# A change to a kernel

A Trainium2 kernel in Tile. Each change is traced through the code before it is run; then its result is given, and at the end why.

## The inputs

From the reference program:

~~~python
D_MODEL = 1024
BATCH = 1
SEQ = 512
DEPTH = 1
SSD_EXPAND = 2
D_INNER = SSD_EXPAND * D_MODEL
SSD_HEAD_DIM = 64
SSD_HEADS = D_INNER // SSD_HEAD_DIM
SSD_GROUPS = 4
SSD_HEADS_PER_GROUP = SSD_HEADS // SSD_GROUPS
D_STATE = 128
D_CONV = 5
SSD_CHUNK = 128
CONV_DIM = D_INNER + 2 * SSD_GROUPS * D_STATE
NORM_EPS = 1e-5
ATTN_HEAD_DIM = 64
DIL_PATTERNS = ((128, 1), (512, 4), (2048, 16))
N_PATTERNS = len(DIL_PATTERNS)
HEADS_PER_PATTERN = 4
ATTN_HEADS = N_PATTERNS * HEADS_PER_PATTERN
ATTN_WIDTH = ATTN_HEADS * ATTN_HEAD_DIM
ATTN_OUT_WIDTH = HEADS_PER_PATTERN * ATTN_HEAD_DIM
D_FF = 4 * D_MODEL
N_BRANCHES = 2
IN_SPLITS = (D_INNER, CONV_DIM, SSD_HEADS, SSD_HEADS, ATTN_WIDTH, ATTN_WIDTH, ATTN_WIDTH, N_BRANCHES * D_MODEL)
IN_COLS = sum(IN_SPLITS)
kernel_name = "hybrid_ssd_dilated_attn_gated_deepnorm"
_drawn_inputs = setup_inputs
def setup_inputs(seed: int = 0) -> dict:
    key = jax.random.key(seed)
    ks = jax.random.split(key, 24)
    beta = (8.0 * DEPTH) ** -0.25
    nrm = lambda k, shape: jax.random.normal(k, shape, dtype=jnp.float32)
    def dt_bias(k):
        dt = jnp.exp(jax.random.uniform(k, (SSD_HEADS,), minval=math.log(1e-3), maxval=math.log(1e-1)))
        return dt + jnp.log(-jnp.expm1(-dt))
    return {
        "x": nrm(ks[0], (BATCH, SEQ, D_MODEL)),
        "w_in": nrm(ks[1], (D_MODEL, IN_COLS)) * D_MODEL ** -0.5,
        "b_gate": 0.02 * nrm(ks[2], (N_BRANCHES * D_MODEL,)),
        "conv_w": nrm(ks[3], (D_CONV, CONV_DIM)) * D_CONV ** -0.5,
        "conv_b": 0.02 * nrm(ks[4], (CONV_DIM,)),
        "dt_bias_f": dt_bias(ks[5]),
        "dt_bias_b": dt_bias(ks[6]),
        "a_log_f": jnp.log(jax.random.uniform(ks[7], (SSD_HEADS,), minval=1.0, maxval=16.0)),
        "a_log_b": jnp.log(jax.random.uniform(ks[8], (SSD_HEADS,), minval=1.0, maxval=16.0)),
        "d_skip": 1.0 + 0.1 * nrm(ks[9], (SSD_HEADS,)),
        "ssd_norm_w": 1.0 + 0.1 * nrm(ks[10], (D_INNER,)),
        "w_proj_ssd": nrm(ks[11], (D_INNER, D_MODEL)) * D_INNER ** -0.5 * beta,
        "w_proj_attn": nrm(ks[12], (ATTN_OUT_WIDTH, D_MODEL)) * ATTN_OUT_WIDTH ** -0.5 * beta,
        "w_out": nrm(ks[13], (D_MODEL, D_MODEL)) * D_MODEL ** -0.5 * beta,
        "ln1_g": 1.0 + 0.1 * nrm(ks[14], (D_MODEL,)),
        "ln1_b": 0.02 * nrm(ks[15], (D_MODEL,)),
        "w_up": nrm(ks[16], (D_MODEL, D_FF)) * D_MODEL ** -0.5 * beta,
        "w_down": nrm(ks[17], (D_FF, D_MODEL)) * D_FF ** -0.5 * beta,
        "ln2_g": 1.0 + 0.1 * nrm(ks[18], (D_MODEL,)),
        "ln2_b": 0.02 * nrm(ks[19], (D_MODEL,)),
    }
def setup_inputs(seed=0):
    import zlib
    import numpy as np
    out = dict(_drawn_inputs(seed))
    spreads = {}
    factors = {'b_gate': 8.0,
     'conv_b': 8.0,
     'd_skip': 6.31,
     'ssd_norm_w': 3.61,
     'ln1_b': 2.86,
     'ln2_b': 2.859}
    for name, (base, spread) in spreads.items():
        noise = np.random.default_rng([zlib.crc32(name.encode()), seed]).standard_normal(out[name].shape)
        drawn = base * np.exp(spread * noise) if base else spread * noise
        out[name] = __import__('jax').numpy.asarray(drawn.astype(out[name].dtype))
    for name, factor in factors.items():
        out[name] = (out[name] * factor).astype(out[name].dtype)
    return out
~~~

## The kernel

This version passes the check below. Parts that the changes do not touch are left out, as marked.

~~~python
import math
from contextlib import ExitStack
import numpy as np
import concourse.bass as bass
import concourse.tile as tile
from concourse import mybir
from concourse._compat import with_exitstack
F32 = mybir.dt.float32
F32R = mybir.dt.float32r
AF = mybir.ActivationFunctionType
ALU = mybir.AluOpType
AX = mybir.AxisListType
P = 128
S = 512
D = 1024
KT = D // P
NCH = S // P
HEADS = 32
GROUPS = 4
HD = 64
EPS = 1e-5
ALPHA = 2.0 ** 0.25
NEG = -1e30
NU = 2
UP_ORDER = [range(8), [4, 5, 6, 7, 0, 1, 2, 3]]
DN_ORDER = [6, 7, 4, 5]
QT = 1.36
CS = 3
WARM = 9
PRIO = 100
TAIL = 4
VC = 416
QT = 1.36
QUOTA = [4, 4, 5, 15]
V_CW, V_CB, V_BG, V_DSK, V_NW = 0, 120, 144, 160, 176
def f32(ap):
    return ap.bitcast(F32)
@with_exitstack
def hybrid_layer_kernel(ctx: ExitStack, tc: tile.TileContext, t: dict, out: bass.AP):
    nc = tc.nc
    act, dve, pool, pe, dma = nc.scalar, nc.vector, nc.gpsimd, nc.tensor, nc.sync
    const = ctx.enter_context(tc.tile_pool(name="const", bufs=1))
    wp = ctx.enter_context(tc.tile_pool(name="wp", bufs=2))
    dram = ctx.enter_context(tc.tile_pool(name="dram", bufs=1, space=bass.MemoryType.DRAM))
    ident = const.tile([P, P], F32, name="ident")
    epsv = const.tile([P, 32], F32, name="epsv")
    pool.memset(epsv[:, 0:1], 4.0 * EPS)
    pool.memset(epsv[:, 1:2], EPS)
    dr_acr = dram.tile([64, S], F32, name="dr_acr")
    dr_ear = dram.tile([64, S], F32, name="dr_ear")
    dr_qk = dram.tile([12, P, S], F32, name="dr_qk")
    dr_v = dram.tile([S, 768], F32, name="dr_v")
    dr_gate = dram.tile([16, P, S], F32, name="dr_gate")
    dr_st = dram.tile([S, 8], F32, name="dr_st")
    dr_w0 = dram.tile([S, 4], F32, name="dr_w0")
    fillers = [("q", j) for j in range(6)] + [("k", j) for j in range(6)] + [("g", j) for j in range(16)]
    def col_tile(kind, j):
        base = {"z": 0, "x": 16, "B": 32, "C": 36, "q": 40, "k": 46, "g": 52}[kind]
        return t["w_in"][base + j]
    class Stream:
        def __init__(self):
            self.srcs, self.raw, self.hl, self.n, self.end = [], {}, {}, 0, None
        def add(self, ap, width=1024, hold=None):
            self.srcs.append((ap, width, hold))
        def load(self, i):
            if i < len(self.srcs) and i not in self.raw and (self.end is None or i < self.end):
                ap, width, hold = self.srcs[i]
                r = wp.tile([P, 1024], F32, name=f"wraw{i}", tag="wraw", bufs=3)
                self.raw[i] = r
                if i > 1:
                    dma.dma_start(r[:, :width], ap)
                else:
                    act.dma_start(r[:, :512], ap[:, :512])
        def load_rest(self, i):
            dma.dma_start(self.raw[i][:, 512:], self.srcs[i][0][:, 512:])
        def prep(self, i):
            if i < len(self.srcs) and i not in self.hl and (self.end is None or i < self.end):
# ... lines 78 to 82 left out
                if hold:
                    h = held[hold[0]].tile([P, 1024], F32R, name=f"wh{i}", tag=f"h{hold[1]}", bufs=1)
                    l = held[hold[0]].tile([P, 1024], F32R, name=f"wl{i}", tag=f"l{hold[1]}", bufs=1)
                else:
                    h = wp.tile([P, 1024], F32R, name=f"wh{i}", tag="wh", bufs=2)
                    l = wp.tile([P, 1024], F32R, name=f"wl{i}", tag="wl", bufs=2)
                with tc.high_priority(PRIO):
                    a = act.copy(h[:, :width], r[:, :width])
                    v = dve.tensor_sub(l[:, :width], r[:, :width], f32(h[:, :width]))
# ... lines 92 to 95 left out
        def halves(self, i):
            h = wp.tile([P, 1024], F32R, name=f"wh{i}", tag="wh", bufs=2)
            l = wp.tile([P, 1024], F32R, name=f"wl{i}", tag="wl", bufs=2)
            self.hl[i] = (h, l)
            return h, l, self.raw[i]
        def get(self, ahead=1):
            i = self.n
            self.n += 1
            self.prep(i)
            for j in range(i, i + 4):
                self.load(j)
            for j in range(i + 1, i + 1 + ahead):
                self.prep(j)
            return self.hl.pop(i)
    held = {}
    ws = Stream()
    pinned = {}
    def pin(key, ins):
        if key in pinned:
            tc.add_manual_dep(ins.ins, pinned[key], mybir.DependencyInfo(mybir.DependencyClass.NoSync, mybir.DependencyReason.DATA), reason="order")
        pinned[key] = ins.ins.name
        return ins
    def on_act(fn, *args, **kw):
        with tc.high_priority(PRIO):
            return pin("a", fn(*args, **kw))
    def on_dve(fn, *args, **kw):
        with tc.high_priority(PRIO):
            return pin("v", fn(*args, **kw))
    def quarters(ps, wh, wl, rs, late="w", first=True, last=True):
# ... lines 125 to 136 left out
    def mm3(ps, ls, rs, first=True, last=True, check=True):
        n = len(ls)
        for i, ((lh, ll), (rh, rl)) in enumerate(zip(ls, rs)):
            pe.matmul(ps, lh, rh, start=(first and i == 0), stop=False, skip_group_check=not check)
            pe.matmul(ps, lh, rl, start=False, stop=False, skip_group_check=not check)
            ins = pe.matmul(ps, ll, rh, start=False, stop=(last and i == n - 1), skip_group_check=not check)
        return ins
    edge = ctx.enter_context(tc.tile_pool(name="edge", bufs=1, side="right"))
    edge.tile([P, 56], F32, name="edge")
    vq_ctx = ExitStack()
    vq = vq_ctx.enter_context(tc.tile_pool(name="vq", bufs=1, side="right"))
    ps_ctx = ExitStack()
    psp = ps_ctx.enter_context(tc.tile_pool(name="psp", bufs=2, space=bass.MemoryType.PSUM))
    def ps_tile(tag, name, bufs):
        return psp.tile([P, 512], F32, name=name, tag=tag, bufs=bufs)
    pa = ExitStack()
    cp = pa.enter_context(tc.tile_pool(name="cp", bufs=1))
    tri = cp.tile([P, 5, P], F32, name="tri")
    vec = cp.tile([P, 192], F32, name="vec")
    dtv = cp.tile([P, P], F32, name="dtv", tag="dtv", bufs=1)
    t_le, t_ge, t_gt, t_lt, ones = (tri[:, i, :] for i in range(5))
    xp = pa.enter_context(tc.tile_pool(name="xp", bufs=1))
    se = pa.enter_context(tc.tile_pool(name="se", bufs=2))
    class Work:
        late = None
        def tile(self, shape, dt, name, tag, bufs):
            home = se if tag in ("sq", "x", "acc", "B", "C") else self.late
            return home.tile(shape, dt, name=name, tag=tag, bufs=bufs)
# ... lines 165 to 168 left out
    for g in range(GROUPS):
# ... lines 170 to 178 left out
        while light or conv:
            if light and (not conv or (na - len(light)) * (nb + 1) <= (nb - len(conv) + 1) * (na - 1)):
                seq.append(light.pop(0))
            else:
                seq.append(conv.pop(0))
        mix.append(seq)
    for k, j in plan0 + mix[0] + mix[1] + mix[2] + mix[3]:
        ws.add(col_tile(k, j))
    xh = [xp.tile([P, S], F32R, name=f"xh{k}") for k in range(KT)]
    xl = [xp.tile([P, S], F32R, name=f"xl{k}") for k in range(KT)]
    xs_hl = list(zip(xh, xl))
    warm = sp.tile([P, S], mybir.dt.bfloat16, name="warm", tag="sq", bufs=2)
    dve.memset(warm, 0.0)
    ps_w = ps_tile("tp", "ps_warm", 3)
    for _ in range(WARM):
        pe.matmul(ps_w, warm[:, :P], warm, start=True, stop=True)
    xr = vq.tile([P, KT, S], F32, name="xr")
# ... lines 196 to 206 left out
    for i, c in ((0, 0), (0, 1), (1, 1), (1, 0)):
        wvq[i, c] = vq.tile([P, 4, VC], F32, name=f"wv{i}{c}")
# ... lines 209 to 214 left out
    tok = cp.tile([P, NCH, P], F32, name="tok")
    acr = cp.tile([P, NCH, 64], F32, name="acr")
    wdec = cp.tile([P, NCH, 64], F32, name="wdec")
    etot = cp.tile([P, NCH, 64], F32, name="etot")
    def first_tiles():
        FH, SH = slice(0, 512), slice(512, 1024)
        bh, bl, br = ws.halves(0)
        ch_, cl, cr = ws.halves(1)
        def x_sub(k):
            on_dve(dve.tensor_sub, xl[k], xr[:, k, :], f32(xh[k]))
        def low(l, r, h, cs):
            on_dve(dve.tensor_sub, l[:, cs], r[:, cs], f32(h[:, cs]))
# ... lines 227 to 239 left out
        for k in range(4, KT):
            on_act(act.copy, xh[k], xr[:, k, :])
            x_sub(k)
            if k == 4:
                low(cl, cr, ch_, SH)
        two = [(kind, ps_tile("mm", f"ps_{kind}0", 3), ws.get(0)) for kind in "BC"]
        steps = [(0, xh, 0), (0, xl, 0)]
        for k in range(1, KT):
            steps += [(0, xh, k), (1, xh, k - 1), (0, xl, k)]
        steps.append((1, xh, KT - 1))
        for n, (wx, xx, k) in enumerate(steps):
            for kind, ps, w in two:
                pe.matmul(ps, w[wx][:, k * P:(k + 1) * P], xx[k], start=(n == 0), stop=(n == len(steps) - 1))
        return two
    def v_dt_stage(two):
        LO, HI = slice(0, 256), slice(256, 512)
# ... lines 256 to 266 left out
        def w_high(p):
            h = vq.tile([P, 4, VC], F32R, name=f"vh{p}", tag="vh", bufs=2)
            l = vq.tile([P, 4, VC], F32R, name=f"vl{p}", tag="vl", bufs=2)
            wops[p] = h, l
            on_act(act.copy, h, w_of[p])
        def w_low(p):
            h, l = wops[p]
            on_dve(dve.tensor_sub, l, w_of[p], f32(h))
        def a_high(p):
            sa = aops[p] = vq.tile([P, 2, 4, 256], F32R, name=f"vs{p}", tag="vs", bufs=3)
            on_act(act.copy, sa[:, 0], a_of[p])
        def a_low(p):
            sa = aops[p]
            on_dve(dve.tensor_sub, sa[:, 1], a_of[p], f32(sa[:, 0]))
        def product(p):
# ... lines 282 to 298 left out
            vo[p] = vq.tile([P, 2, VC], F32, name=f"vo{p}", tag="vo", bufs=3)
        def save(p, q):
            name, row, col, sign = outs[p]
            on_act(act.activation, vo[p][:, q, :], chain[name][q][:, :VC], AF.Copy, scale=sign)
            if q:
                n = min(768, (col + 1) * VC) - col * VC
                dst = dr_v[row * 256:(row + 1) * 256, col * VC:col * VC + n].rearrange("(q p) n -> p q n", p=P)
                if p in (6, 7, 2):
                    pool.dma_start(dst, vo[p][:, :, :n], accum_op=ALU.add)
                else:
                    dma.dma_start(dst, vo[p][:, :, :n])
        def dt_add(p):
            row = outs[p][1]
            part = xb[:, row * 2:row * 2 + 2, :]
            other = part if p in (6, 7) else dtv[:, 0:64].unsqueeze(1).to_broadcast([P, 2, 64])
            on_dve(dve.tensor_add, part, vo[p][:, :, VC - 64:], other)
        def conv_part(kind, ps, ci):
            dst = sp.tile([P, S], F32, name=f"{kind}0", tag=kind, bufs=8 if kind == "x" else 2)
            fm[kind, 0] = dst
            acc = sp.tile([P, S], F32, name=f"acc{ci}", tag="acc", bufs=2)
            w = lambda k: vec[:, V_CW + ci * 5 + k:V_CW + ci * 5 + k + 1]
            def start():
                on_act(act.activation, acc, ps, AF.Identity, bias=vec[:, V_CB + ci:V_CB + ci + 1], scale=w(2))
            def taps(lo, hi):
                for k, (o0, o1, i0, i1) in ((0, (2, S, 0, S - 2)), (1, (1, S, 0, S - 1)), (3, (0, S - 1, 1, S)), (4, (0, S - 2, 2, S)))[lo:hi]:
                    on_dve(dve.scalar_tensor_tensor, acc[:, o0:o1], ps[:, i0:i1], w(k), acc[:, o0:o1], op0=ALU.mult, op1=ALU.add)
            def tanh():
                on_act(act.activation, dst, acc, AF.Tanh)
            def end():
                on_dve(dve.scalar_tensor_tensor, dst, dst, 1.0, acc, op0=ALU.add, op1=ALU.mult)
            return start, taps, tanh, end
        x0 = vq.tile([P, 2, 4, 256], F32R, name="vs0", tag="vs", bufs=3)
# ... lines 331 to 334 left out
        ws.hl[2] = x0h, x0l
        wx = ws.get(0)
        ps_x0 = ps_tile("mm", "ps_x0", 3)
        for _ in quarters(ps_x0, *wx, xs_hl):
            pass
        (b_start, b_taps, b_tanh, b_end), (c_start, c_taps, c_tanh, c_end) = [conv_part(kind, ps, 16 if kind == "B" else 20) for kind, ps, w in two]
        w_high(1)
# ... lines 342 to 423 left out
    def cumsum_stage():
# ... lines 425 to 442 left out
        rows = sp.tile([64, S], F32, name="rows", tag="xw", bufs=1)
        act.copy(rows, pr[:64, :])
        dma.dma_start(dr_acr, rows)
        erows = sp.tile([64, S], F32, name="erows", tag="xwh", bufs=2)
# ... lines 447 to 449 left out
    def conv_silu(ps, ci, dst):
        w = lambda k: vec[:, V_CW + ci * 5 + k:V_CW + ci * 5 + k + 1]
        acc = sp.tile([P, S], F32, name=f"acc{ci}", tag="acc", bufs=2)
        act.activation(acc, ps, AF.Identity, bias=vec[:, V_CB + ci:V_CB + ci + 1], scale=w(2))
        for k, (o0, o1, i0, i1) in ((0, (2, S, 0, S - 2)), (1, (1, S, 0, S - 1)), (3, (0, S - 1, 1, S)), (4, (0, S - 2, 2, S))):
            dve.scalar_tensor_tensor(acc[:, o0:o1], ps[:, i0:i1], w(k), acc[:, o0:o1], op0=ALU.mult, op1=ALU.add)
        act.activation(dst, acc, AF.Tanh)
        dve.scalar_tensor_tensor(dst, dst, 1.0, acc, op0=ALU.add, op1=ALU.mult)
    def tile_task(kind, j):
        wh, wl = ws.get()
        ps = ps_tile("mm", f"ps_{kind}{j}", 3)
        yield from quarters(ps, wh, wl, xs_hl)
        evict(kind, j, ps)
        yield QT
    def evict(kind, j, ps):
        if kind == "x":
            dst = sp.tile([P, S], F32, name=f"x{j}", tag="x", bufs=8)
            conv_silu(ps, j, dst)
            fm["x", j] = dst
        elif kind in "BC":
            dst = sp.tile([P, S], F32, name=f"{kind}{j}", tag=kind, bufs=2)
# ... lines 471 to 476 left out
        elif kind == "g":
            st = xp.tile([P, S], F32, name=f"g{j}", tag="stage", bufs=2)
            act.activation(st, ps, AF.Tanh, scale=0.5, bias=vec[:, V_BG + j:V_BG + j + 1])
            dma.dma_start(dr_gate[j], st)
        else:
            st = xp.tile([P, S], F32, name=f"{kind}{j}", tag="stage", bufs=2)
# ... lines 483 to 489 left out
    def bg(seq):
        for k, j in seq:
            yield from tile_task(k, j)
# ... lines 493 to 497 left out
    def square_split(g):
        sqh = sp.tile([P, S], F32R, name=f"sqh{g}", tag="xw", bufs=1)
        sql = sp.tile([P, S], F32R, name=f"sql{g}", tag="G2", bufs=1)
        act.copy(sqh, tail[g])
        dve.tensor_sub(sql, tail[g], f32(sqh))
        if not onesr:
            onesr.append(cp.tile([P, P], F32R, name="onesr", tag="dtv", bufs=1))
            act.copy(onesr[0], ones)
        sq_hl[g] = sqh, sql
    def norm(g):
        ps = ps_tile("tp", f"ps_ms{g}", 3)
        for i, sq in enumerate(sq_hl.pop(g)):
            pe.matmul(ps, onesr[0], sq, start=(i == 0), stop=(i == 1))
        rr = sp.tile([P, S], F32, name=f"rr{g}", tag="sq", bufs=2)
        act.activation(rr, ps, AF.Ln, bias=epsv[:, 0:1], scale=1.0 / 512.0)
        act.activation(rr, rr, AF.Exp, scale=-0.5)
        for j in range(4 * g, 4 * g + 4):
            dve.scalar_tensor_tensor(ys[j], ys[j], vec[:, V_NW + j:V_NW + j + 1], rr, op0=ALU.mult, op1=ALU.mult)
    def y_out(ys_):
        pys = []
        for n, (g, pr, xt, ms, sqs) in enumerate(ys_):
            py = ps_tile(*(("y", f"ps_y{4 * g + pr}", 2) if n < 2 else ("tp", f"ps_y{4 * g + pr}", 3)))
            for c in range(NCH):
                for hh in range(2):
                    hs = slice((pr * 2 + hh) * HD, (pr * 2 + hh + 1) * HD)
                    pe.matmul(py[hh * HD:(hh + 1) * HD, ch(c)], xt[c][:, hs], ms[hh][:, ch(c)], start=True, stop=True)
            pys.append(py)
        for (g, pr, xt, ms, sqs), py in zip(ys_, pys):
            j = 4 * g + pr
            dve.tensor_add(fm["x", j], fm["x", j], py)
    def gate(ys_):
        for g, pr, xt, ms, sqs in ys_:
            j = 4 * g + pr
            dve.tensor_mul(ys[j], ys[j], fm["x", j])
            sq = sp.tile([P, S], F32, name=f"sq{j}", tag="sq", bufs=2)
            act.activation(sq, ys[j], AF.Square)
            if pr:
                dve.tensor_add(sq, sq, sqs[-1])
            sqs.append(sq)
            tail[g] = sq
    late = [None]
    rows_of, be_of = {}, {}
    def load_rows(h):
        if h < HEADS:
            for d in range(2):
                rows_of[h, d] = sp.tile([P, S], F32, name=f"bc{h}_{d}", tag="bc", bufs=4)
                dma.dma_start(rows_of[h, d], dr_acr[d * 32 + h:d * 32 + h + 1, :].to_broadcast([P, S]))
    def load_be(j):
        if j < 16:
            be_of[j] = sp.tile([P, 2, S], F32, name=f"be{j}", tag="be", bufs=2)
            for hh in range(2):
                dma.dma_start(be_of[j][hh * HD:(hh + 1) * HD], dr_ear.rearrange("(d h) s -> h d s", d=2)[2 * j + hh:2 * j + hh + 1].to_broadcast([HD, 2, S]))
    def ssd(g):
        xs = [fm["x", 4 * g + j] for j in range(4)]
        B, C = fm["B", g], fm["C", g]
# ... lines 553 to 555 left out
        bth = sp.tile([P, S], F32R, name=f"bth{g}", tag="bth", bufs=1)
        btl = sp.tile([P, S], F32R, name=f"btl{g}", tag="btl", bufs=1)
# ... lines 558 to 563 left out
        for i, m in enumerate((t_le, t_ge)):
            cbm = sp.tile([P, NCH, P], F32, name=f"cb{i}_{g}", tag=f"cb{i}", bufs=1)
            dve.tensor_mul(cbm, ps.rearrange("p (c l) -> p c l", c=NCH), m.unsqueeze(1).to_broadcast([P, NCH, P]))
            cb.append(cbm)
        yield 3.0 if g else 10.0
        if late[0]:
# ... lines 570 to 572 left out
        for c0 in range(0, NCH, 2):
# ... lines 574 to 577 left out
            for ps, c in zip(pss, (c0, c0 + 1)):
                xtok = sp.tile([P, S], F32, name=f"xt{g}_{c}", tag="xt", bufs=4)
                act.copy(xtok, ps)
                xt.append(xtok)
            yield 2.0
        bc = lambda ap: ap.unsqueeze(2).to_broadcast([P, 8, HD])
# ... lines 584 to 586 left out
        def weigh(i, d, c):
            hs = slice(d * 32 + g * 8, d * 32 + g * 8 + 8)
            xw = sp.tile([P, S], F32, name=f"xw{g}_{d}_{c}", tag="xw", bufs=1)
            dve.tensor_mul(h3(xw), h3(xt[c]), bc(wdec[:, c, hs]))
            xwh = sp.tile([P, S], F32R, name=f"xwh{g}_{d}_{c}", tag="xwh", bufs=2)
            xwl = sp.tile([P, S], F32R, name=f"xwl{g}_{d}_{c}", tag="xwl", bufs=2)
            ins = act.copy(xwh, xw)
            dve.tensor_sub(xwl, xw, f32(xwh))
            xws.append((xwh, xwl))
            return ins
        weigh(*steps[0])
        ready = late[0]
        for n, (i, d, c) in enumerate(steps):
# ... lines 600 to 606 left out
            pv = sp.tile([P, S], F32, name=f"pv{g}_{d}_{nx}", tag="pv", bufs=6)
            if i == 0:
                act.copy(pv, ps)
            else:
                pool.tensor_mul(h3(pv), h3(prev[d, c]), bc(etot[:, c, hs]))
                with tc.high_priority(PRIO):
                    dve.tensor_add(pv, pv, ps)
            prev[d, nx] = pv
# ... lines 615 to 621 left out
        def head(pr, hh):
            h = g * 8 + pr * 2 + hh
            bf, bb = rows_of.pop((h, 0)), rows_of.pop((h, 1))
            U = sp.tile([P, S], F32, name=f"U{h}", tag="U", bufs=2)
            tag, bufs = (("G1", 4), ("G1", 4), ("xwh", 2), ("xwl", 2))[pr]
            G1 = sp.tile([P, S], F32, name=f"G1_{h}", tag=tag, bufs=bufs)
# ... lines 628 to 638 left out
            else:
                G2 = sp.tile([P, S], F32, name=f"G2_{h}", tag="G2", bufs=1)
# ... lines 641 to 647 left out
        for pr in range(4):
# ... lines 649 to 664 left out
            ms = []
            with tc.issue_after(ins.ins):
                ms.append(head(pr, 0))
            yield 7.0
            if pr == 2 and g == GROUPS - 1:
                y_out(pend)
                gate(pend)
                pend = []
            ms.append(head(pr, 1))
            yield 7.0
            pend.append((g, pr, xt, ms, sqs))
        late[0] = pend
    def run(a, b, ta, tb):
# ... lines 678 to 691 left out
    with tc.manual_schedule(engines={mybir.EngineType.PE}):
# ... lines 693 to 695 left out
        yp = yp_ctx.enter_context(tc.tile_pool(name="yp", bufs=1, side="right", reuse_waits="tile"))
        ys = [yp.tile([P, S], F32, name=f"y{j}", tag="y", bufs=17) for j in range(16)]
        sp.late = pa.enter_context(tc.tile_pool(name="sp", bufs=2, reuse_waits="tile"))
        cums = cumsum_stage()
        for n, _ in enumerate(bg(plan0[3:])):
            if n in (6, 9):
                next(cums, None)
    with tc.manual_schedule(engines={mybir.EngineType.PE}):
        for g in range(GROUPS):
            rest = len(mix[g]) - (TAIL if g == 3 else 0)
# ... lines 706 to 708 left out
        for n, (k, j) in enumerate(mix[3][rest:]):
            for _ in tile_task(k, j):
                pass
            if n == 0:
                square_split(3)
# ... lines 714 to 717 left out
    for n, (d, i) in enumerate(a_order):
# ... lines 719 to 722 left out
        if n >= 12:
            ws.add(t["w_out"][n - 8], hold=("wo", n - 12))
    for k in range(4):
        ws.add(t["w_out"][k])
# ... lines 727 to 729 left out
    mx = mp.enter_context(tc.tile_pool(name="mx", bufs=1, reuse_waits="tile"))
    mixa = [mx.tile([P, S], F32, name=f"mixa{d}", tag="mix", bufs=9) for d in range(8)]
    mixl = []
    ath = [mx.tile([P, S], F32R, name=f"ath{i}") for i in range(2)]
    atl = [mx.tile([P, S], F32R, name=f"atl{i}") for i in range(2)]
    yhp = yp_ctx.enter_context(tc.tile_pool(name="yhp", bufs=1, side="right", reuse_waits="tile"))
    gp = yp_ctx.enter_context(tc.tile_pool(name="gp", bufs=2, side="right", reuse_waits="tile"))
    yh = [yhp.tile([P, S], F32R, name=f"yh{j}") for j in range(16)]
    yl = []
    for j in range(16):
        yl.append(yp.tile([P, S], F32R, name=f"yl{j}", tag="y", bufs=17))
# ... lines 741 to 744 left out
    ap = at_ctx.enter_context(tc.tile_pool(name="ap", bufs=1, reuse_waits="tile"))
    aq = at_ctx.enter_context(tc.tile_pool(name="aq", bufs=1, side="right", reuse_waits="tile"))
    def attention():
        vc = ap.tile([P, 4, 512], F32, name="vc")
        acs = [ap.tile([P, S], F32, name=f"ac{i}", tag="vf", bufs=2) for i in range(2)]
        v0 = ap.tile([P, 5, 256], F32, name="v0")
        qk, pt0 = {}, {}
        def tile_qk(n):
            qk[n] = [(ap if n % 2 else aq).tile([P, S], F32, name=f"{x}{n}", tag=f"{x}{n % 2}", bufs=1) for x in "qk"]
        def load_qk(n):
            dma.dma_start(qk[n][0], dr_qk[n])
            dma.dma_start(qk[n][1], dr_qk[6 + n])
        def tile_pt0(n):
            pt0[n // 4, n % 4] = ap.tile([P, 256], F32, name=f"pt0_{n // 4}{n % 4}")
# ... lines 759 to 763 left out
        b12 = ap.tile([P, 8, P], F32, name="b12")
        ptc = {(gg, jj): ap.tile([P, 4, P], F32, name=f"pt{gg}_{jj}") for gg in range(2) for jj in range(4)}
        tts = [ap.tile([P, 4, P], F32, name=f"tt{n}", tag="tt", bufs=3) for n in range(3)]
        st0 = ap.tile([P, NCH, 2, 4], F32, name="st0")
        stc = ap.tile([P, 2, 2, 4, 4], F32, name="stc")
        nm0 = ap.tile([P, NCH, 4], F32, name="nm0")
        nmc = ap.tile([P, 2, 4, 4], F32, name="nmc")
        s0 = ap.tile([P, 4, 2, 4], F32, name="s0")
        mxx = ap.tile([P, 4, 4], F32, name="mxx")
        wg = ap.tile([P, 3, 4, 4], F32, name="wg")
        td = ap.tile([P, 3, 4, 4], F32, name="td")
        w0 = ap.tile([P, NCH, 4], F32, name="w0")
        b0 = aq.tile([P, 4, 256], F32, name="b0")
# ... lines 777 to 783 left out
        def pair_tiles(n, name):
            tag, bufs = (("tp", 3), ("y", 2))[n]
            return [ps_tile(tag, f"{name}_{hh}", bufs) for hh in range(2)]
# ... lines 787 to 798 left out
                    jj = 2 * i + hh
                    for bb in range(2):
                        b = bp * 2 + bb
                        k0, k1 = kr[b]
                        w, o = k1 - k0, k0 - (P * b - 64)
                        pt = pt0[jj, b]
                        dve.tensor_add(pt[:, :w], pss[hh][:, bb * 256 + o:bb * 256 + o + w], b0[:, jj, o:o + w])
                        dve.reduce_max(st0[:, b, 0, jj:jj + 1], pt[:, :w], axis=AX.X)
                        nm = nm0[:, b, jj:jj + 1]
                        dve.tensor_scalar(nm, st0[:, b, 0, jj:jj + 1], -1.0, None, op0=ALU.mult)
                        act.activation(pt[:, :w], pt[:, :w], AF.Exp, bias=nm, accum_out=st0[:, b, 1, jj:jj + 1])
                yield 3.5
        dma.dma_start(vc, dr_v.rearrange("(i r) d -> i r d", r=4)[:, :, 0:512])
        dma.dma_start(v0[:, 1:4, :], dr_v[64:448, 512:768].rearrange("(c p) d -> p c d", p=P))
        dma.dma_start(v0[0:64, 0, :], dr_v[0:64, 512:768])
        dma.dma_start(v0[0:64, 4, :], dr_v[448:512, 512:768])
        dma.dma_start(dr_st.rearrange("(b p) m -> p b m", p=P), st0.rearrange("p b a j -> p b (a j)"))
        for gg in range(2):
            for i in range(2):
                tl = 2 + gg * 2 + i
                tile_qk(tl)
                load_qk(tl)
                qf, kf = qk[tl]
                pss = pair_tiles(i, f"ps_s{tl}")
                for r in range(4):
                    rs = slice(r * P, (r + 1) * P)
                    for hh in range(2):
                        pr = slice(hh * HD, (hh + 1) * HD)
                        pe.matmul(pss[hh][:, rs], qf[pr, rs], kf[pr, rs], start=True, stop=True)
                for hh in range(2):
                    jj = i * 2 + hh
                    pt = ptc[gg, jj]
                    dve.tensor_add(pt, pss[hh].rearrange("p (r k) -> p r k", r=4), b12[:, gg * 4 + jj:gg * 4 + jj + 1, :].to_broadcast([P, 4, P]))
                    ms = stc[:, gg, 0, :, jj]
                    dve.reduce_max(ms, pt, axis=AX.X)
                    nm = nmc[:, gg, jj, :]
                    dve.tensor_scalar(nm, ms, -1.0, None, op0=ALU.mult)
                    for r in range(4):
                        act.activation(pt[:, r, :], pt[:, r, :], AF.Exp, bias=nm[:, r:r + 1], accum_out=stc[:, gg, 1, r, jj:jj + 1])
                yield 4.0
        dma.dma_start(s0, dr_st.rearrange("(i r) (a j) -> i r a j", r=4, a=2))
        m = [s0[:, :, 0, :], stc[:, 0, 0], stc[:, 1, 0]]
        den = [s0[:, :, 1, :], stc[:, 0, 1], stc[:, 1, 1]]
        dve.tensor_tensor(mxx, m[1], m[2], op=ALU.max)
        dve.tensor_tensor(mxx, mxx, m[0], op=ALU.max)
        for q in range(3):
            dve.tensor_sub(wg[:, q], m[q], mxx)
        act.activation(wg, wg, AF.Exp)
        for q in range(3):
            dve.tensor_mul(td[:, q], wg[:, q], den[q])
        dve.tensor_add(td[:, 0], td[:, 0], td[:, 1])
        dve.tensor_add(td[:, 0], td[:, 0], td[:, 2])
        dve.reciprocal(td[:, 0], td[:, 0])
        for q in range(3):
            dve.tensor_mul(wg[:, q], wg[:, q], td[:, 0])
        dma.dma_start(dr_w0.rearrange("(i r) j -> i r j", r=4), wg[:, 0])
        dma.dma_start(w0, dr_w0.rearrange("(b p) j -> p b j", p=P))
        yield 9.0
        pcl, pn = {}, {}
        nt = [0]
        def tt_tile(name):
            nt[0] += 1
            n = nt[0] % 7
            if n < 4:
                return (aq, ap)[n // 2].tile([P, 4, P], F32, name=name, tag=("q0", "k0", "q1", "k1")[n], bufs=1)
            return ap.tile([P, 4, P], F32, name=name, tag="tt", bufs=3)
        def class_t(i, hh, gg):
            jj = 2 * i + hh
            pt = ptc[gg, jj]
            dve.tensor_mul(pt, pt, wg[:, 1 + gg, :, jj].unsqueeze(2).to_broadcast([P, 4, P]))
            ps = ps_tile("tp", f"ps_pt{gg}_{jj}", 3)
            for r in range(4):
                pe.transpose(ps[:, r * P:(r + 1) * P], pt[:, r, :], ident)
            tt = tt_tile(f"tt{gg}_{jj}")
            act.copy(tt.rearrange("p r q -> p (r q)"), ps)
            return tt
        def class_v(i, ptt):
            pcl[i] = ps_tile("y", f"ps_ac{i}", 2)
            for r in range(4):
                for gg in range(2):
                    for hh in range(2):
                        v = vc[:, r, (gg * 2 + i) * P + hh * HD:(gg * 2 + i) * P + (hh + 1) * HD]
                        pe.matmul(pcl[i][hh * HD:(hh + 1) * HD, r * P:(r + 1) * P], v, ptt[hh, gg][:, r, :], start=(gg == 0), stop=(gg == 1))
        cuts = [[(0, 64, 0), (64, 192, 1)], [(0, 128, 1), (128, 256, 2)], [(0, 128, 2), (128, 256, 3)], [(0, 128, 3), (128, 192, 4)]]
        def near_t(i, b):
            w = kr[b][1] - kr[b][0]
            for hh in range(2):
                pt = pt0[2 * i + hh, b]
                dve.tensor_scalar(pt[:, :w], pt[:, :w], w0[:, b, 2 * i + hh:2 * i + hh + 1], None, op0=ALU.mult)
            ps = ps_tile("tp", f"ps_pn{i}_{b}", 3)
            tt = tt_tile(f"tn{i}_{b}")
            for hh in range(2):
                for q, (c0, c1, ck) in enumerate(cuts[b]):
                    pe.transpose(ps[:c1 - c0, (q * 2 + hh) * P:(q * 2 + hh + 1) * P], pt0[2 * i + hh, b][:, c0:c1], ident)
            if all(c1 - c0 == P for c0, c1, _ in cuts[b]):
                act.copy(tt.rearrange("p r q -> p (r q)"), ps)
            else:
                for q, (c0, c1, ck) in enumerate(cuts[b]):
                    act.copy(tt[:c1 - c0, 2 * q:2 * q + 2, :], ps[:c1 - c0, q * 256:(q + 1) * 256].rearrange("p (h q) -> p h q", h=2))
            return tt
        def near_v(i, b, tt):
            if b == 0:
                pn[i] = ps_tile("y", f"ps_an{i}", 2)
            for q, (c0, c1, ck) in enumerate(cuts[b]):
                for hh in range(2):
                    pr = slice(hh * HD, (hh + 1) * HD)
                    n = c1 - c0
                    pe.matmul(pn[i][pr, b * P:(b + 1) * P], v0[:n, ck, (2 * i + hh) * HD:(2 * i + hh + 1) * HD], tt[:n, q * 2 + hh, :], start=(q == 0), stop=(q == 1))
            if b == NCH - 1:
                merge(i)
        def merge(i):
            ac = acs[i]
            act.copy(ac.rearrange("p (i r) -> p i r", r=4), pcl[i].rearrange("p (r i) -> p i r", r=4))
            dve.tensor_add(ac, ac, pn[i])
            act.copy(ath[i], ac)
            dve.tensor_sub(atl[i], ac, f32(ath[i]))
        todo = []
        def later():
            while todo:
                todo.pop(0)()
        for i in range(2):
            tts = {}
            for hh in range(2):
                for gg in range(2):
                    tts[hh, gg] = class_t(i, hh, gg)
                    yield 1.4
            later()
            todo.append(lambda i=i, tts=tts: class_v(i, tts))
            for b in range(NCH):
                tt = near_t(i, b)
                yield 2.4
                if b == 2:
                    later()
                todo.append(lambda i=i, b=b, tt=tt: near_v(i, b, tt))
        later()
    ps_a = {}
    def proj_a(d, i):
        wh, wl = ws.get()
        if i == 0:
            ps_a[d] = ps_tile("mm", f"ps_pa{d}", 3)
        ps = ps_a[d]
        yield from quarters(ps, wh, wl, y_hl[i * 8:i * 8 + 8], "y" if d == 0 else "w", i == 0, i == 1)
        if i == 1:
            ga = gp.tile([P, S], F32, name=f"ga{d}", tag="ga", bufs=3)
            dma.dma_start(ga, dr_gate[d])
            dve.scalar_tensor_tensor(mixa[d], ga, 1.0, ps, op0=ALU.add, op1=ALU.mult)
        yield QT
    def proj_b(d):
        wh, wl = wb[d // 4]
        o = (d % 4) * 2
        gb = gbs[d]
        ps = ps_tile("tp", f"ps_pb{d}", 3)
        mm3(ps, [(wh[:, (o + k) * P:(o + k + 1) * P], wl[:, (o + k) * P:(o + k + 1) * P]) for k in range(2)], list(zip(ath, atl)))
        dve.scalar_tensor_tensor(gb, gb, 1.0, ps, op0=ALU.add, op1=ALU.mult)
        dve.tensor_add(gb, gb, mixa[d])
        mixl.append(mx.tile([P, S], F32R, name=f"mixl{d}", tag="mix", bufs=9))
        act.copy(mixh[d], gb)
        dve.tensor_sub(mixl[d], gb, f32(mixh[d]))
    def proj_bg(order):
        for d, i in order:
            yield from proj_a(d, i)
    with tc.manual_schedule(engines={mybir.EngineType.PE}):
        run(attention(), proj_bg(a_order[:12]), 73.0, 48 * QT)
    at_ctx.close()
    mh = mp.enter_context(tc.tile_pool(name="mh", bufs=1, reuse_waits="tile"))
    mixh = [mh.tile([P, S], F32R, name=f"mixh{d}") for d in range(8)]
    held["wo"] = mp.enter_context(tc.tile_pool(name="wop", bufs=1, reuse_waits="tile"))
    wb_ctx = ExitStack()
    held["wb"] = wb_ctx.enter_context(tc.tile_pool(name="wbp", bufs=1, reuse_waits="tile"))
    gbp = wb_ctx.enter_context(tc.tile_pool(name="gbp", bufs=1, reuse_waits="tile"))
    gbs = [gbp.tile([P, S], F32, name=f"gb{d}") for d in range(8)]
    for d in range(8):
        dma.dma_start(gbs[d], dr_gate[8 + d])
    wb = [ws.get() for _ in range(2)]
    wo, wu = [], []
    for d, i, bs in ((6, 0, (0, 1)), (6, 1, (2, 3)), (7, 0, (4, 5)), (7, 1, (6, 7))):
        for _ in proj_a(d, i):
            pass
        wo.append(ws.get())
        for q in bs:
            proj_b(q)
    wb_ctx.close()
    yp_ctx.close()
    ps_ctx.close()
    lp = ctx.enter_context(tc.tile_pool(name="lp", bufs=1, side="right", reuse_waits="tile"))
    h1 = [lp.tile([P, D], F32, name=f"h1_{i}") for i in range(4)]
    st2 = [lp.tile([P, 3, 6], F32, name=f"st2_{i}") for i in range(4)]
    ht_ctx = ExitStack()
    hp = ht_ctx.enter_context(tc.tile_pool(name="hp", bufs=1, side="right", reuse_waits="tile"))
    ht = hp.tile([P, 2, KT, S], F32R, name="ht")
    hth, htl = ht[:, 0], ht[:, 1]
    hf_ctx = ExitStack()
    hf = hf_ctx.enter_context(tc.tile_pool(name="hf", bufs=1, side="right", reuse_waits="tile")).tile([P, KT, S], F32, name="hf")
    def load_ln(pool_, i):
        g = pool_.tile([P, 2, D], F32, name=f"ln{i}")
        dma.dma_start(g, t["ln"][2 * i:2 * i + 2].rearrange("(o a) d -> o a d", o=1).to_broadcast([P, 2, D]))
        return g
    ln_end = []
    def layer_norm(r, g, eps, tag):
        with tc.high_priority(PRIO):
            ln_end.append(layer_norm_(r, g, eps, tag))
    def layer_norm_(r, g, eps, tag):
        st = lp.tile([P, 2, 6], F32, name=f"st{tag}", tag="bst", bufs=2)
        mv = lp.tile([P, 32], F32, name=f"mv{tag}", tag="bmv", bufs=2)
        for i in range(2):
            dve.bn_stats(st[:, i, :], r[:, i * 512:(i + 1) * 512])
        dve.bn_aggr(mv[:, 0:2], st)
        act.activation(mv[:, 1:2], mv[:, 1:2], AF.Sqrt, bias=epsv[:, eps:eps + 1])
        dve.reciprocal(mv[:, 1:2], mv[:, 1:2])
        dve.scalar_tensor_tensor(r, r, mv[:, 0:1], g[:, 0, :], op0=ALU.subtract, op1=ALU.mult)
        return dve.scalar_tensor_tensor(r, r, mv[:, 1:2], g[:, 1, :], op0=ALU.mult, op1=ALU.add)
    for b in range(NU, 4):
        ws.add(t["w_up"][b])
    ws.end = len(ws.srcs)
    for c in range(2):
        for i in DN_ORDER:
            ws.add(t["w_dn"][1, c, i], hold=("dn", i) if c else None)
    pw = ctx.enter_context(tc.tile_pool(name="pw", bufs=1, space=bass.MemoryType.PSUM, reuse_waits="tile"))
    def bank(n, name):
        return pw.tile([P, 512], F32, name=name, tag=f"b{n}", bufs=1)
    pso_b = [(6, 7), (5, 2), (3, 4), (0, 1)]
    pso_t = [bank(n, f"ps_o{n}") for n in range(8)]
    pso = [[pso_t[n] for n in b] for b in pso_b]
    def out_mm(i, k, wh, wl):
        ts_ = slice(i * P, (i + 1) * P)
        for c in range(2):
            cs = slice(c * 512, (c + 1) * 512)
            mm3(pso[i][c], [(mixh[k][:, ts_], mixl[k][:, ts_])], [(wh[:, cs], wl[:, cs])], first=(k == 0), last=(k == KT - 1))
    wu_ctx = ExitStack()
    held["wu"] = wu_ctx.enter_context(tc.tile_pool(name="wu", bufs=1, side="right", reuse_waits="tile"))
    for k in range(4):
        w = ws.get(2)
        if 0 < k <= NU:
            wu.append(ws.get(1))
        for i in range(4):
            out_mm(i, k, *w)
        if k == 0:
            g1 = load_ln(held["wu"], 0)
        dma.dma_start(h1[k], t["x"][k * P:(k + 1) * P, :])
    def out_tail(i):
        for k in range(4):
            out_mm(i, 4 + k, *wo[k])
            if i == 3 and k == 1:
                h1_transpose(1)
        for c in range(2):
            cs = slice(c * 512, (c + 1) * 512)
            dve.scalar_tensor_tensor(h1[i][:, cs], h1[i][:, cs], 2.0 * ALPHA, pso[i][c], op0=ALU.mult, op1=ALU.add)
        layer_norm(h1[i], g1, 0, f"a{i}")
    def h1_transpose(i):
        ts_ = slice(i * P, (i + 1) * P)
        for q in range(2):
            ps = bank(pso_b[i][q], f"ps_ht{i}{q}")
            for k in range(4):
                pe.transpose(ps[:, k * P:(k + 1) * P], h1[i][:, (q * 4 + k) * P:(q * 4 + k + 1) * P], ident)
            hs = hth[:, q * 4:q * 4 + 4, ts_]
            p3 = ps.rearrange("p (k s) -> p k s", k=4)
            act.copy(hs, p3)
            dve.tensor_sub(htl[:, q * 4:q * 4 + 4, ts_], p3, f32(hs))
            act.copy(hf[:, q * 4:q * 4 + 4, ts_], p3)
    ht_hl = [(hth[:, k, :], htl[:, k, :]) for k in range(KT)]
    pre = []
    def up_mm(ps, wh, wl, ts_):
        for _ in quarters(ps[:, ts_], wh, wl, [(h[:, ts_], l[:, ts_]) for h, l in ht_hl], "h"):
            pass
    def up_first(i):
        pre.append(bank((6, 7, 5, 2)[i], f"ps_u0_{i}"))
        cs = slice(0, 256)
        return quarters(pre[i][:, cs], *wu[i], [(h[:, cs], l[:, cs]) for h, l in ht_hl], "h")
    out_tail(0)
    out_tail(1)
    out_tail(2)
    h1_transpose(0)
    out_tail(3)
    for _ in up_first(0):
        pass
    h1_transpose(2)
    last_up = up_first(1)
    for _ in range(3):
        next(last_up)
    h1_transpose(3)
    for _ in last_up:
        pass
    mp.close()
    fp = ctx.enter_context(tc.tile_pool(name="fp", bufs=1, reuse_waits="tile"))
    r2 = {}
    def up_block(ch, b):
        if b % 4 == 0:
            r2[ch, b // 4] = fp.tile([P, 4, S], F32, name=f"r{ch}_{b // 4}", tag=f"r{b // 4}", bufs=1 + b // 4)
        if ch == 0 and b < NU:
            ps = pre[b]
            up_mm(ps, *wu[b], slice(256, 512))
        else:
            ps = bank((0, 1)[b % 2], f"ps_u{ch}_{b}")
            up_mm(ps, *ws.get(), slice(0, 512))
        r = r2[ch, b // 4][:, b % 4, :]
        act.activation(r, ps, AF.Relu)
        act.activation(r, r, AF.Square)
    for b in range(NU):
        up_block(0, b)
    wu_ctx.close()
    LO, HI = slice(0, 256), slice(256, 512)
    mov = {"A11": (ht, 0, LO), "A12": (ht, 4, LO), "A22": (ht, 4, HI), "S3": (ht, 0, HI)}
    def act_split(name, src):
        if name == "S3":
            d = ht[:, :, 0:4, HI]
        else:
            d = fp.tile([P, 2, 4, 256], F32R, name=name)
            mov[name] = (d, 0, slice(0, 256))
        act.copy(d[:, 0], src)
        dve.tensor_sub(d[:, 1], src, f32(d[:, 0]))
    def act_sums():
        a11, a12, a21, a22 = hf[:, 0:4, LO], hf[:, 4:8, LO], hf[:, 0:4, HI], hf[:, 4:8, HI]
        s3 = fp.tile([P, 4, S], F32, name="s3", tag="r1", bufs=2)[:, :, LO]
        dve.tensor_sub(s3, a11, a21)
        dve.tensor_sub(a22, a21, a22)
        act_split("S1", a22)
        dve.tensor_sub(a11, a22, a11)
        act_split("S2", a11)
        dve.tensor_add(a12, a12, a11)
        act_split("S4", a12)
        return s3
    PAIRS = [(0, 4), (0, 6)] + [(ch, b) for ch in range(1, 4) for b in (4, 6, 0, 2)]
    raw_w, op_w = {}, {}
    xw_ = {}
    def pair_load(n, j):
        if n < len(PAIRS):
            ch, b = PAIRS[n]
            raw_w[n, j] = wp.tile([P, 1024], F32, name=f"pr{n}_{j}", tag="wraw", bufs=3)
            dma.dma_start(raw_w[n, j], t["w_up"][ch * 8 + b + j])
    slot_n = [2]
    LENT = {"pc0": 1, "pd1": 3}
    def slot(name):
        if name in LENT:
            both = qp.tile([P, 2, 1024], F32R, name=name, tag=f"wq{LENT[name]}", bufs=1)
            return both[:, 0, :], both[:, 1, :]
        if name in ("pb0", "pc1"):
            return [qp.tile([P, 1024], F32R, name=f"{name}{x}", tag=f"c{x}", bufs=2) for x in "hl"]
        s_ = slot_n[0] % 3
        slot_n[0] += 1
        if s_ < 2:
            return [wp.tile([P, 1024], F32R, name=f"{name}{x}", tag=f"w{x}", bufs=2) for x in "hl"]
        return [fp.tile([P, 1024], F32R, name=f"{name}{x}", tag=f"x{x}", bufs=1) for x in "hl"]
    def wsplit(h, l, src):
        act.copy(h, src)
        dve.tensor_sub(l, src, f32(h))
    K0, K1 = slice(0, 512), slice(512, 1024)
    def pair_prep(n, e):
        if n >= len(PAIRS):
            return
        r0, r1 = raw_w[n, 0], raw_w.get((n, 1))
        if e == 0:
            h, l = slot(f"pa{n}")
            wsplit(h, l, r0)
            op_w[n, "B11"], op_w[n, "B21"] = (h, l, K0), (h, l, K1)
        elif e == 1:
            h, l = slot(f"pb{n}")
# ... lines 1155 to 1173 left out
    def qmul(ps, a, n, w, first):
        src, k0, cs = mov[a]
        h, l, ws_ = op_w.pop((n, w))
        seq = [(h, x, k) for k in range(4) for x in range(2)] + [(l, 0, k) for k in range(4)]
        for i, (w_, x, k) in enumerate(seq):
            wk = slice(ws_.start + k * P, ws_.start + (k + 1) * P)
            pe.matmul(ps[:, LO], w_[:, wk], src[:, x, k0 + k, cs], start=(first and i == 0), stop=(i == 11), skip_group_check=not first)
    px = {}
    def half(n, f, cs):
        ch, b = PAIRS[n]
        b += f
        return r2[ch, b // 4][:, b % 4, cs]
    def temp(name):
        return fp.tile([P, 256], F32, name=name, tag=name[:2], bufs=1)
    def relu2(r):
        act.activation(r, r, AF.Relu)
        act.activation(r, r, AF.Square)
    def up_seg(n, seg):
# ... lines 1192 to 1194 left out
        if seg == 0:
            if b % 4 == 0:
                r2[ch, b // 4] = fp.tile([P, 4, S], F32, name=f"r{ch}_{b // 4}", tag=f"r{b // 4}", bufs=1 + b // 4)
# ... lines 1198 to 1232 left out
    SLOTS = [dict(B11=0, B12=1, B22=2, B21=3), dict(B11=2, B12=1, B21=0, B22=3), dict(B11=3, B12=1, B21=2, B22=0)]
    def load_quarter(ch, name):
        if ch < 3:
            half_, c = int(name[1]) - 1, int(name[2]) - 1
            q = qp.tile([P, 2, 1024], F32, name=f"wq{ch}_{name}", tag=f"wq{SLOTS[ch][name]}", bufs=1)
            for j in range(2):
                dma.dma_start(q[:, j, :], t["w_dn"][ch // 2, c, (ch % 2) * 4 + half_ * 2 + j])
            quarter[ch, name] = q
    SEQ = [1, 5, 6, 3, 7, 2, 4]
    def acts(ch):
        return r2[ch, 0][:, :, LO], r2[ch, 1][:, :, LO], r2[ch, 0][:, :, HI], r2[ch, 1][:, :, HI]
    def operands(ch, p):
        a11, a12, a21, a22 = acts(ch)
        b11, b12, b21, b22 = [quarter.get((ch, x)) for x in ("B11", "B12", "B21", "B22")]
        return {1: (a11, b11), 5: (a21, b11), 6: (a21, b11), 3: (a21, b22), 7: (a11, b12), 2: (a12, b21), 4: (a22, b11)}[p]
    def add_halves(dst, src):
        for j in range(2):
            pool.dma_start(dst[:, j, :], src[:, j, :], accum_op=ALU.add)
    def sums(ch, p):
        a11, a12, a21, a22 = acts(ch)
        b11, b12, b21, b22 = [quarter.get((ch, x)) for x in ("B11", "B12", "B21", "B22")]
        if p == 1:
            add_halves(b11, b12)
# ... lines 1256 to 1260 left out
        elif p == 6:
            add_halves(b11, b21)
            dve.scalar_tensor_tensor(a11, a21, -1.0, a22, op0=ALU.mult, op1=ALU.subtract)
            dve.tensor_add(a21, a12, a21)
        load = {3: "B11", 7: "B12", 2: "B22", 4: "B21"}.get(p)
        if load:
            load_quarter(ch + 1, load)
    def split(ch, p):
        a, w = operands(ch, p)
        ah = fp.tile([P, 4, 256], F32R, name=f"ah{ch}{p}", tag="ah", bufs=2)
        al = fp.tile([P, 4, 256], F32R, name=f"al{ch}{p}", tag="al", bufs=2)
# ... lines 1272 to 1274 left out
        for j in range(2):
            h = qp.tile([P, 1024], F32R, name=f"ch{ch}{p}{j}", tag="ch", bufs=2)
            l = qp.tile([P, 1024], F32R, name=f"cl{ch}{p}{j}", tag="cl", bufs=2)
            act.copy(h, w[:, j, :])
            dve.tensor_sub(l, w[:, j, :], f32(h))
            wc.append((h, l))
        return ah, al, wc
    def prepare(ch, n):
        if n == 7:
            ch, n = ch + 1, 0
        if ch == 3:
            return None
        ops = split(ch, SEQ[n])
        sums(ch, SEQ[n])
        return ops
    BANKS = {"X": (0, 1), "Z": (3, 4)}
    chain = {}
    OUTS = {1: ("X", (0, 0, 1)), 5: ("Z", (1, 1, 1)), 6: ("X", (0, 1, -1)), 3: ("Z", (0, 1, 1)), 7: ("X", (1, 1, -1)), 2: ("Z", (0, 0, 1)), 4: ("X", (1, 0, 1))}
# ... lines 1293 to 1323 left out
    pair_load(1, 0)
    with tc.issue_after(ln_end[-1].ins):
        pair_prep(0, 0)
    hf_ctx.close()
    qp = wq_ctx.enter_context(tc.tile_pool(name="qp", bufs=1, side="right", reuse_waits="tile"))
    with tc.issue_after(ln_end[-1].ins):
        pair_prep(0, 1)
    act_split("S3", s3)
    load_quarter(0, "B11")
    with tc.manual_schedule(engines={mybir.EngineType.PE}):
        up_seg(0, 0)
        pair_prep(0, 2)
# ... lines 1336 to 1355 left out
    def down_next(c, n):
        return product(c, SEQ[n], ops)
    with tc.manual_schedule(engines={mybir.EngineType.PE}):
        for c in range(3):
            for q in range(4):
# ... lines 1361 to 1374 left out
                for _ in pr:
                    pass
                if q < 3:
                    ops = prepare(c, 2 * q + 1)
                pair_prep(n + 1, 0)
                up_seg(n, 2)
                if q < 3:
                    for _ in product(c, SEQ[2 * q + 1], ops):
                        pass
                    ops = prepare(c, 2 * q + 2)
                else:
# ... lines 1386 to 1395 left out
    dn = held["dn"] = ctx.enter_context(tc.tile_pool(name="dn", bufs=1, side="right", reuse_waits="tile"))
    g2 = load_ln(dn, 1)
    ff = {}
    def split_pair(n):
        i = DN_ORDER[n] - 4
        src = r2[3, i // 2][:, (i % 2) * 2:(i % 2) * 2 + 2, :]
        if n % 2:
            fh = fp.tile([P, 2, S], F32R, name=f"fh{n}", tag="ah", bufs=2)
            fl = fp.tile([P, 2, S], F32R, name=f"fl{n}", tag="al", bufs=2)
        else:
            hl = fp.tile([P, 4, S], F32R, name=f"fhl{n}", tag="r1", bufs=2)
            fh, fl = hl[:, 0:2, :], hl[:, 2:4, :]
        act.copy(fh, src)
        dve.tensor_sub(fl, src, f32(fh))
        ff[n] = (fh, fl)
    def ln_half(i, c, mv):
        cs = slice(c * 512, (c + 1) * 512)
        dve.scalar_tensor_tensor(h1[i][:, cs], h1[i][:, cs], mv[:, 0:1], g2[:, 0, cs], op0=ALU.subtract, op1=ALU.mult)
        dve.scalar_tensor_tensor(h1[i][:, cs], h1[i][:, cs], mv[:, 1:2], g2[:, 1, cs], op0=ALU.mult, op1=ALU.add)
        dma.dma_start(out[i * P:(i + 1) * P, cs], h1[i][:, cs])
    def down_mm(ps, i, n, w, q, width):
        ts_ = slice(i * P, (i + 1) * P)
        for kk in range(2):
            ws_ = slice(kk * 512 + q * width, kk * 512 + (q + 1) * width)
            mm3(ps[:, :width], [(ff[n][0][:, kk, ts_], ff[n][1][:, kk, ts_])], [(w[0][:, ws_], w[1][:, ws_])], first=(n == 0 and kk == 0), last=(n == 3 and kk == 1))
    def add_out(ps, i, col, width, slot):
        hs = slice(col, col + width)
        dve.tensor_add(h1[i][:, hs], h1[i][:, hs], ps[:, :width])
        dve.bn_stats(st2[i][:, slot, :], h1[i][:, hs])
# ... lines 1425 to 1427 left out
    for n in range(4):
        w = ws.get()
        for i in range(4):
            down_mm(pss[i], i, n, w, 0, 512)
    wt = [ws.get() for _ in range(4)]
    for i in range(4):
        add_out(pss[i], i, 0, 512, 0)
    for i in range(4):
# ... lines 1436 to 1441 left out
        mv = lp.tile([P, 32], F32, name=f"mvb{i}", tag="bmv", bufs=2)
# ... lines 1443 to 1462 left out
    def cols(w):
        k, n = w.shape
        return c(w.reshape(k // P, P, n // P, P).transpose(2, 1, 0, 3)).reshape(n // P, P, k)
# ... lines 1466 to 1485 left out
def kernel(**inputs):
# ... lines 1487 to 1490 left out
    for name, a in _layout({k: np.asarray(v) for k, v in inputs.items()}).items():
        arrays[f"in_{name}_dram"] = a
        aps[name] = nc.dram_tensor(f"in_{name}_dram", a.shape, mybir.dt.from_np(a.dtype), kind="ExternalInput").ap()
    out = nc.dram_tensor("out_0_dram", (S, D), F32, kind="ExternalOutput").ap()
    with tile.TileContext(nc) as tc:
        hybrid_layer_kernel(tc, aps, out)
    r = _run(nc, [arrays], core_ids=[0])
    return np.asarray(r.results[0]["out_0_dram"]).reshape(1, S, D)
~~~

## The check

Each version is built for the chip and then run in the instruction-level simulator with its race detector on. The run must end, and the outputs must be finite and agree with the reference within bounds. A version can fail by a data race, a semaphore race, a deadlock, NaN or inf, wrong values, a read of memory that it has not written, or a refusal by the build. The simulator fills memory that was never written with NaN and refuses most reads of bytes that still belong to an earlier tile. Tile gives a tile its slot at its first write; tiles of one tag take their slots in the order in which the code first writes them, while other ready work may be reordered; a deadlock over slots is found when the kernel is built. The race detector takes semaphore waits and drains, with what follows from them, as order. Queue order serves between TensorE's matmuls and transposes, except in the row-tile case below; on another engine it does not order a compute instruction's write after an earlier compute instruction's read, whatever the distance. It also counts as data races, when nothing orders them, two engines on one PSUM bank and 32-partition quadrant, reads included; two matmuls from different row tiles of one tiling mode into one bank and quadrant; and two Pool instructions in which different Q7 cores both read or both write the same 16 partitions, the cores being counted from each operand's start partition. A wait on an engine's compute instruction covers its earlier compute instructions. Most reads of SBUF or PSUM bytes last written under another tensor's name are refused, padding included.

## Change 1, to the kernel above

~~~diff
--- before.py
+++ after.py
@@ -971,12 +971,13 @@
         dma.dma_start(gbs[d], dr_gate[8 + d])
     wb = [ws.get() for _ in range(2)]
     wo, wu = [], []
-    for d, i, bs in ((6, 0, (0, 1)), (6, 1, (2, 3)), (7, 0, (4, 5)), (7, 1, (6, 7))):
-        for _ in proj_a(d, i):
-            pass
-        wo.append(ws.get())
-        for q in bs:
-            proj_b(q)
+    with tc.manual_schedule(engines={mybir.EngineType.PE}):
+        for d, i, bs in ((6, 0, (0, 1, 2)), (6, 1, (3, 4, 5)), (7, 0, (6,)), (7, 1, (7,))):
+            for _ in proj_a(d, i):
+                pass
+            wo.append(ws.get())
+            for q in bs:
+                proj_b(q)
     wb_ctx.close()
     yp_ctx.close()
     ps_ctx.close()
~~~

### Trace

1. The diff has a single hunk.
 - It wraps the last four `proj_a` trips in `with tc.manual_schedule(engines={mybir.EngineType.PE}):`, so TensorE takes these matmuls in the order written.
 - It changes the `bs` tuples from (0,1), (2,3), (4,5), (6,7) to (0,1,2), (3,4,5), (6,), (7,).
 - Touched are, among others, PSUM tags `mm` (3 bufs) and `tp` (3 bufs), the SBUF tag `mix` (9 bufs), and `wh`/`wl`/`wraw`, `gbs`, `wb`, `mixh` and `ath`/`atl`. No shape, tile name, tag or operand is new.

2. Question: does some `proj_b(q)` now read `mixa[q]` before it is written? `mixa[d]` is written only in `proj_a(d, 1)`, by `dve.scalar_tensor_tensor(mixa[d], ga, 1.0, ps, ...)`. The trips by hand:
 - Trip (6,0) calls `proj_b` 0, 1 and 2. The earlier `run(attention(), proj_bg(a_order[:12]), ...)` covers twelve (d, i) pairs. The four left for this loop are (6,0), (6,1), (7,0) and (7,1), which leaves 16 − 4 = 12 for d = 0 to 5, both halves. The line that fills `a_order` is left out, but the loop's own pairs fit that count. `mixa[0..5]` are therefore written earlier in the code.
 - Trip (6,1) writes `mixa[6]`, then calls `proj_b` 3, 4 and 5, whose inputs are already there.
 - Trip (7,0) calls `proj_b(6)`; `mixa[6]` came in the trip before.
 - Trip (7,1) drains `proj_a(7, 1)`, which writes `mixa[7]`, then calls `proj_b(7)`.
 Every read follows its write in program order, and Tile turns that into a semaphore dependency.

3. Question: does `mixl` keep its indexing? `mixl.append(...)` runs once for each `proj_b`, in the order 0,1,2,3,4,5,6,7. `out_mm` reads `mixl[k]`, so index k still matches d = k. `mixh[d]` is indexed directly.

4. Question: can the nine `mix` slots jam now that the first writes come in another order? The new order is mixa0 to mixa5, mixl0, mixl1, mixl2, mixa6, mixl3, mixl4, mixl5, mixl6, mixa7, mixl7.
 - The first nine tiles fill the slots: six `mixa` and three `mixl`.
 - The tenth, mixa6, needs a release. mixa0's last reader is `dve.tensor_add(gb, gb, mixa[d])` in `proj_b(0)`, ahead of it in the code.
 - mixl3, mixl4, mixl5 and mixl6 can take the slots of mixa1, mixa2, mixa3 and mixa4, whose adds all lie in earlier or the same `proj_b` calls. mixl3, for example, is first written after the add that ends mixa3 itself.
 - mixa7 takes mixa5's slot, freed in `proj_b(5)`.
 - mixl7 is the sixteenth and last tile. It needs a seventh release, mixa6's, made by the add in `proj_b(6)`.
 Sixteen tiles need seven releases, and seven are available in time. The slots come from a free pool, so mixl0, which lives until `out_mm`, need not be the one replaced. No slot wait points forward in the code.

5. Question: does a fixed TensorE order make a matmul wait for something behind it on TensorE? Taking trip (6,0) in order:
 - `proj_a(6, 0)` needs its `wh`/`wl` pair from `ws.get()` and one `mm` bank, `ps_pa6`.
 - The three `mm3` groups follow. They read `wb[0]` for d = 0 to 3, fetched before the loop by `wb = [ws.get() for _ in range(2)]`, and `ath`/`atl`, written in `merge` within the attention block.
 - Each takes a `tp` bank: ps_pb0, ps_pb1 and ps_pb2 fill three. ps_pb3 in trip (6,1) waits for the DVE read of ps_pb0, `dve.scalar_tensor_tensor(gb, gb, 1.0, ps, ...)`. That needs `gbs[0]`, loaded by a DMA ahead of the loop, and nothing later on TensorE.
 - ps_pb6 and ps_pb7 wait in the same way on ps_pb3 and ps_pb4.
 Every wait leads to an instruction earlier in the code, so written order cannot close a cycle here.

6. Weight stream: the sequence of `ws.get()` calls is unchanged: two for `wb`, then one in `proj_a` and one for `wo` per trip. `wo.append(ws.get())` still comes before the `proj_b` calls. A `wh` slot frees after the matmuls of an earlier `proj_a`, which are earlier on TensorE as well. The `wb` and `wo` halves go to `held` pools with bufs=1 and tags of their own, so they do not take `wh` slots. The bodies of `prep` and `quarters` are partly left out; `proj_a` with `quarters` already ran under a manual TensorE schedule in the preceding `run` block.

7. PSUM accumulation: the group in `ps_a[6]` stays open from (6,0) to (6,1) while `proj_b(0)`, `proj_b(1)` and `proj_b(2)` issue start flags. The Trainium skill's PSUM page says a first matmul clears `has_written` only over its own 2 KiB bank and the quadrants written. `ps_pb*` under `tp` and `ps_pa6` under `mm` are live at once as [P, 512] F32 tiles, one full bank each, so they lie in different banks. The same holds for `ps_a[7]`, open across `proj_b(6)`. The tags total 3 + 3 + 2 = 8 banks, as before.

8. Bank conflicts between engines: DVE reads `ps_pb0` while TensorE writes `ps_pb1`, in another bank. Reuse of a `tp` bank waits for the release that follows the DVE read. The operands span 128 partitions, so no separate row tiles arise.

9. End of the block: `wb_ctx.close()`, `yp_ctx.close()` and `ps_ctx.close()` stand outside the `with`, after the same set of accesses. The later pools (`lp`, `hp`, `hf`, `pw`) carry `reuse_waits="tile"`, so `pso_t` banks and `h1` wait for the old tiles. `wb[1]` is last read by `proj_b(7)`, still ahead of the close. A matmul of `out_mm` on a bank last held by `ps_pb7` waits for its DVE reader.

10. SBUF space and instruction legality do not change: the tile set is identical, and each operation keeps its engine and operands. `gbs` has eight separate tiles, so calling three `proj_b` in one trip reuses none of them.

11. Weighing: no fault is found. The riskiest new access is the write of mixa6 after three `mixl` tiles have filled the ninth slot; `dve.tensor_add(gb, gb, mixa[d])` in `proj_b(0)` frees its slot ahead of it. Second is `proj_b(6)` one trip earlier, closed by the write of `mixa[6]` in (6,1). The arithmetic per tile is untouched, so the forecast is a pass; the remaining doubt is the scheduler's handling of another manual block.

Verdict before the run: it passes the check (chance of passing: 90 in 100).

### Result

The version passed the check. It also gave the right result on a Trainium2 chip.

## Why change 1 passed

A near version read memory that it had not written, or went out of bounds:

~~~text
RuntimeError: Attempt to read data for sbuf tensor mixa7_4783 (id: 691) accessed memory that's potentially conflicting with
  - mixa6_4782 (line 731, id: 690)
~~~

From that version to this one:

~~~diff
--- before.py
+++ after.py
@@ -973,5 +973,5 @@
     wo, wu = [], []
     with tc.manual_schedule(engines={mybir.EngineType.PE}):
-        for d, i, bs in ((6, 0, (0, 1, 2)), (6, 1, (3, 4, 5)), (7, 0, (6, 7)), (7, 1, ())):
+        for d, i, bs in ((6, 0, (0, 1, 2)), (6, 1, (3, 4, 5)), (7, 0, (6,)), (7, 1, (7,))):
             for _ in proj_a(d, i):
                 pass
~~~

The place that could most easily break is the read `dve.tensor_add(gb, gb, mixa[d])` in `proj_b(7)`. `mixa[7]` has one printed writer: `dve.scalar_tensor_tensor(mixa[d], ga, 1.0, ps, op0=ALU.add, op1=ALU.mult)`, under `if i == 1` in `proj_a(7, 1)`. The passing tuples put `proj_b(7)` in trip (7,1), after `for _ in proj_a(d, i): pass` has drained that write.

The near version had `(7, 0, (6, 7))` and `(7, 1, ())`, so `proj_b(7)` was written one trip before the writer. Tile gives a slot at first write and takes dependencies from code order, so no earlier write exists for that read to wait on. Its message refuses a read of `mixa7_4783` because the bytes are potentially conflicting with `mixa6_4782`, a tile of the same tag `mix`. The message names the tiles but not the instruction; the `tensor_add` in `proj_b(7)` is the only printed reader of `mixa[7]`. The same message supports the rule that a tile must be written, in code order, before it is read. Whether the near version also harms a chip is not run.

The other `proj_b` calls read tiles written earlier: `mixa[0]` to `mixa[5]` before the loop (the fill of `a_order` is partly left out), and `mixa[6]` in trip (6,1), one trip before `proj_b(6)`. `mixl` is still appended in order 0 to 7, as `mixl[k]` in `out_mm` needs.

The trace in hindsight. The forecast was right. Step 2 decided it: it put the write of `mixa[7]` in trip (7,1), ahead of `proj_b(7)`, which is exactly what the near version broke.

Step 4 is right that the seven releases needed are available in time. The first write of `mixl7` in fact follows the adds of all eight `mixa` tiles, `mixa7` included, so one release is to spare.

Step 11 ranks the write of `mixa6` and then `proj_b(6)` as riskiest; the near run broke at `mixa7`.

Step 2 rests on the left-out fill of `a_order`, step 6 on left-out lines for the pool of the `wb` halves. The pass settles the doubt about another manual TensorE block, for this order.

To carry over. When consumer calls are moved between trips of an unrolled loop, place each tile's only writer in trip order and check that every moved reader comes after it in the code, since Tile does not make a read wait for a write that comes later in the code.
